# A change to a kernel

A Trainium2 kernel in raw Bass. Each change is traced through the code before it is run; then its result is given, and at the end why.

## The inputs

From the reference program:

~~~python
D_MODEL = 1024
BATCH = 1
SEQ = 256
DEPTH = 1
MLA_HEADS = 8
MLA_NOPE = 64
MLA_ROPE = 32
MLA_V = 64
MLA_QK = MLA_NOPE + MLA_ROPE
MLA_Q_RANK = 256
MLA_KV_RANK = 128
RET_HEADS = 4
RET_DK = 64
RET_DV = 128
CHUNK = 128
Q_BLOCK = 128
D_FF = 4 * D_MODEL
ROPE_BASE = 10000.0
EPS = 1e-5
MLA_WIDTH = MLA_HEADS * MLA_V
RET_WIDTH = RET_HEADS * RET_DV
MIX_WIDTH = MLA_WIDTH + RET_WIDTH
ALPHA = (2.0 * DEPTH) ** 0.25
BETA = (8.0 * DEPTH) ** -0.25
IN_SPLITS = (MLA_Q_RANK, MLA_KV_RANK, MLA_ROPE,
             RET_HEADS * RET_DK, RET_HEADS * RET_DK, RET_WIDTH, RET_WIDTH)
IN_WIDTH = sum(IN_SPLITS)
IN_OFFSETS = tuple(int(v) for v in np.cumsum(IN_SPLITS)[:-1])
N_META = 16
DN_HEADS = 4
DN_HEAD_DIM = 128
DN_WIDTH = DN_HEADS * DN_HEAD_DIM
DN_CONV = 4
DN_CHUNK = 64
SB_HEADS = 8
SB_HEAD_DIM = 64
SB_WIDTH = SB_HEADS * SB_HEAD_DIM
SB_BLOCK = 128
N_BRANCH = 2
IN_COLS = 4 * DN_WIDTH + 2 * DN_HEADS + 3 * SB_WIDTH + N_BRANCH * D_MODEL
COL_DN_V0 = 2 * DN_WIDTH
def setup_inputs(seed=0):
    out = dict(first_inputs(seed))
    for name, value in second_inputs(seed + 1).items():
        if name != "x":
            out[name + "_2"] = value
    return out
def setup_inputs(seed=0):
    import zlib
    import numpy as np
    out = dict(_drawn_inputs(seed))
    spreads = {}
    factors = {'b_ada': 5.507,
     'mla_q_norm': 8.0,
     'w_uq': 5.159,
     'mla_kv_norm': 8.0,
     'ret_gn_g': 8.0,
     'ret_gn_b': 33.669,
     'ln2_b': 2.765,
     'meta_tokens_2': 4.302,
     'b_gate_2': 8.0,
     'dn_a_log_2': 4.862,
     'dn_norm_g_2': 8.0,
     'ln1_b_2': 2.687,
     'router_group_b_2': 28.537,
     'router_expert_b_2': 32.023,
     'ln2_b_2': 2.852}
    for name, (base, spread) in spreads.items():
        noise = np.random.default_rng([zlib.crc32(name.encode()), seed]).standard_normal(out[name].shape)
        drawn = base * np.exp(spread * noise) if base else spread * noise
        out[name] = __import__('jax').numpy.asarray(drawn.astype(out[name].dtype))
    for name, factor in factors.items():
        out[name] = (out[name] * factor).astype(out[name].dtype)
    return out
~~~

## The kernel

This version passes the check below. Parts that the changes do not touch are left out, as marked.

~~~python
from collections import namedtuple
from contextlib import ExitStack
import numpy as np
import concourse.bass as bass
from concourse import mybir
ALU = mybir.AluOpType
ACT = mybir.ActivationFunctionType
AX = mybir.AxisListType.X
F32 = mybir.dt.float32
I32 = mybir.dt.int32
P = 128
DM = 1024
KD = DM // P
T = 2
NT = T * P
EPS = 1e-5
ALPHA = 2.0 ** 0.25
# ... lines 18 to 22 left out
RH, RDK, RDV = 4, 64, 128
# ... lines 24 to 27 left out
META = 16
# ... lines 29 to 43 left out
AT = chunk_plan()
FIXED = 6
BIG = 2
KNOWN = FIXED + 2
# ... lines 48 to 67 left out
FIXED_END = AT["experts"] + 3 * FIXED // 2 + KNOWN - FIXED
# ... lines 69 to 99 left out
def const_array():
# ... lines 101 to 109 left out
    lg = np.log(1.0 - 2.0 ** (-5.0 - np.arange(RH)))
    sc = RDK ** -0.5
# ... lines 112 to 144 left out
def build(nc, IN, out):
    ctx = ExitStack()
    with ctx:
# ... lines 148 to 161 left out
        S = namedtuple("Semaphores", names)(*[ctx.enter_context(nc.semaphore("s_" + n)) for n in names])
        landed = [S.landed0, S.landed1, S.landed2, S.landed3, S.landed4, S.landed5, S.landed6, S.landed7,
                  S.landed8, S.landed9, S.landed10]
        psum = ctx.enter_context(nc.psum_tensor("psum", [P, 8, 512], F32))
# ... lines 166 to 168 left out
        rowB = sb("rowB", [P, 2, 2, DM])
        gnB = sb("gnB", [P, 2, RH * RDV])
        X = sb("X", [P, T, DM])
        hT = sb("hT", [P, KD, L2])
# ... lines 173 to 182 left out
        def arena(off, *shape):
            n = int(np.prod(shape))
            assert off + n <= SCR, (off, n)
            a = scr[:, off:off + n]
            if len(shape) == 2:
                return a.rearrange("p (a b) -> p a b", b=shape[1])
            if len(shape) == 3:
                return a.rearrange("p (a b c) -> p a b c", b=shape[1], c=shape[2])
            return a
        stat = small[:, 0:24].rearrange("p (t n s) -> p t n s", t=2, s=6)
        mv = small[:, 24:28].rearrange("p (t s) -> p t s", s=2)
# ... lines 194 to 250 left out
        SK = scr[:, 16896:17664].rearrange("p (j n q) -> p j n q", j=2, n=3)
# ... lines 252 to 286 left out
        b_ = lambda n: psum[:, n, :]
# ... lines 288 to 295 left out
        def tr_count(i, t):
            return 2 * (i - 1) + t + 1
# ... lines 298 to 331 left out
        def group_wait(eng, g):
            if ends_chunk(g):
                eng.wait_ge(S.used, GROUPS[g][0] + 1)
            else:
                eng.wait_ge(S.g2_mm, EARLY + sum(not ends_chunk(n) for n in range(g + 1)))
        def tok(t):
            return slice(0, META) if t == 2 else slice(META + t * P, META + (t + 1) * P)
# ... lines 339 to 360 left out
        def zk_at(h):
            return psum[:, ZB[h % 4], 0:384]
        osT = arena(10276 + 5 * 1088, 4, NT)
# ... lines 364 to 369 stand in the diff
        side_before = EARLY - 1 + sum(not ends_chunk(g) for g in range(len(GROUPS)))
        def side_wait(eng, i):
            if i == 0:
                eng.wait_ge(S.g2_mm, EARLY)
            elif i % 4 == 3:
                eng.wait_ge(S.used, AT["dn_z"] + i // 4 + 1)
            else:
                eng.wait_ge(S.g2_mm, side_before + 3 * (i // 4) + i % 4 + 1)
        def pe_side(pe, mm, i, ks=range(KD)):
            n = AT["dn_z"] + i // 4
            if i % 4 == 0:
                landed_wait(pe, n)
            earlier = [j for j in range(i) if SIDE_BANK[j] == SIDE_BANK[i]]
            if earlier:
                pe.wait_ge(S.side_ev, earlier[-1] + 1)
            w = ring_at(n).rearrange("p (k n) -> p k n", k=KD)
            o = psum[:, SIDE_BANK[i], 0:NT]
            for k in ks:
                if i < 4:
                    last = mm(o, hT[:, k, tok(i // 2)], w[:, k, (i % 2) * NT:(i % 2 + 1) * NT],
# ... lines 390 to 393 left out
            if KD - 1 in ks:
                last.then_inc(S.used if i % 4 == 3 else S.g2_mm, 1)
        def act_side(act, i):
# ... lines 397 to 403 left out
            ins.then_inc(S.side_ev, 1)
        def pe_second(pe, mm, transposes, out_proj, raw_transposes, keep_warm):
            tr = nc.tensor.transpose
            landed_wait(pe, AT["sb_qkv"] + 2)
# ... lines 408 to 422 left out
            for g, (n, m, form) in enumerate(GROUPS):
                if g == 0 or ends_chunk(g - 1):
                    landed_wait(pe, n)
# ... lines 426 to 441 left out
                last.then_inc(S.used if ends_chunk(g) else S.g2_mm, 1)
# ... lines 443 to 467 left out
            for t, b in enumerate((3, 7, 4)):
                if t == 0:
                    pe.wait_ge(S.side_ev, 1)
# ... lines 471 to 476 left out
            pe.wait_ge(S.side_ev, 4)
# ... lines 478 to 484 left out
            pe.wait_ge(S.side_ev, 5)
# ... lines 486 to 514 left out
            pe.wait_ge(S.side_ev, 7)
# ... lines 516 to 521 left out
            pe.wait_ge(S.side_ev, 10)
# ... lines 523 to 535 left out
            pe.wait_ge(S.side_ev, 12)
# ... lines 537 to 640 left out
            pe.wait_ge(S.side_ev, 15)
# ... lines 642 to 670 left out
            pe.wait_ge(S.side_ev, 16)
# ... lines 672 to 690 left out
            def branch(i, m, o, src):
# ... lines 692 to 694 left out
                last.then_inc(S.br_mm if m < KD - 1 else S.used, 1)
            def delta_branch(m):
                if m == 0:
                    landed_wait(pe, AT["branch"])
                if m == 1:
                    pe.wait_ge(S.side_ev, N_SIDE)
# ... lines 701 to 713 left out
            pe.wait_ge(S.side_ev, 18)
# ... lines 715 to 735 left out
            landed_wait(pe, AT["branch"] + 1)
            for m in range(KD):
                branch(1, m, psum[:, ZB[m // 2], m % 2 * NT:(m % 2 + 1) * NT], osT)
            pe.wait_ge(S.rt_x, 2)
# ... lines 740 to 746 stand in the diff
            act.wait_ge(S.g2_mm, 1)
            sc.copy(sbv[:, 0, :], b_(6)).then_inc(S.g2_ev, 1)
            act_side(act, 0)
# ... lines 750 to 754 left out
            def evac(g):
                group_wait(act, g)
                b = psum[:, g % 4, :]
                if g < 12:
                    ins = sc.copy(raw[:, g, 3:3 + L2], b[:, 0:L2])
                elif g < 20:
                    ins = sc.activation(sbT[:, g - 12, :], b[:, 0:L2], ACT.Copy, scale=SD ** -0.5 if g < 16 else 1.0)
                elif g < 21:
                    ins = sc.copy(sbv[:, 1, :], b)
                else:
                    ins = sc.copy(sbvm[:, :, :].rearrange("p a d -> p (a d)"), b[:, 0:P])
                ins.then_inc(S.g2_ev, 1)
            def norm_roots(first):
                for i in range(first, first + 4):
# ... lines 769 to 807 left out
            sc.copy(M2[0:META, 1024:1088], psum[0:META, 5, 0:64]).then_inc(S.rd_a, 1)
# ... lines 809 to 818 left out
            sc.copy(x8(M6)[HIGH, :, HIGH], two(0)[HIGH, :, HIGH]).then_inc(S.rd_a, 1)
# ... lines 820 to 852 left out
            log_keep(1)
            act_side(act, 19)
            weights(1)
# ... lines 856 to 869 stand in the diff
            act_experts(act, link, ln_sqrt)
        def dve_second(dve, v, link, chain, residual, normalise, to_hT, proj_wait):
            for a in (ba, dN, kdN):
# ... lines 873 to 938 left out
            v.tensor_tensor(kdN[0:META, 2, :], psum[0:META, 6, META - 1:64:META], dN[0:META, 2, :],
                            ALU.subtract).then_inc(S.dnp, 1)
# ... lines 941 to 952 left out
            for t in range(3):
                r = slice(0, META) if t == 2 else slice(0, P)
                n = META if t == 2 else P
                src = psum[r, t, :].rearrange("p (h d) -> p h d", d=P)
# ... lines 957 to 986 left out
            for r, n in ((1, 3), (2, 6), (3, 8)):
# ... lines 988 to 990 left out
                if r == 2:
                    dve.wait_ge(S.side_ev, 4)
# ... lines 993 to 1070 left out
            def branch_wait(i, m):
                if m < KD - 1:
                    dve.wait_ge(S.br_mm, i * (KD - 1) + m + 1)
                else:
                    dve.wait_ge(S.used, AT["branch"] + i + 1)
            def delta_branch_out(m):
                branch_wait(0, m)
                v.tensor_tensor(mrg[:, m, :], psum[:, 7 if m % 2 == 0 else 3, 0:NT], gat[:, m, :], ALU.mult)\
# ... lines 1079 to 1087 left out
            dve.wait_ge(S.side_ev, 4 + KD)
# ... lines 1089 to 1093 left out
            z_evac(0)
            delta_branch_out(2)
            keep(1, 3)
            keep(1, 4)
# ... lines 1098 to 1108 stand in the diff
            last.then_inc(S.rt_x, 1)
            dve.wait_ge(S.side_ev, N_SIDE + 1)
            for q in range(4):
                branch_wait(1, 2 * q + 1)
                v.tensor_tensor(mtmp[:, q % 2], b_(ZB[q]).rearrange("p (a b) -> p a b", a=2),
                                gat[:, 8 + 2 * q:10 + 2 * q, :], ALU.mult).then_inc(S.mg, 1)
                dve.wait_ge(S.mg, KD + q + 1)
# ... lines 1116 to 1134 stand in the diff
            link(v.scalar_tensor_tensor(X[:, 1, :], X[:, 1, :], mv[:, 1, 0:1], rowB[:, 0, 0, :], ALU.subtract, ALU.mult))
            dve.wait_ge(S.ln_s, ln_count(5, 1))
            link(v.reciprocal(rstd[:, 1:2], sd[:, 1:2]))
            def shift_rows(half):
                f = slice(half * 512, (half + 1) * 512)
                return v.scalar_tensor_tensor(X[:, 1, f], X[:, 1, f], rstd[:, 1:2], rowB[:, 0, 1, f], ALU.mult, ALU.add)
            shift_rows(0).then_inc(S.xn, 1)
            dve_experts(dve, v, link, chain, shift_rows)
        def pool_tail(pool, link, affine, rows):
            pool.wait_ge(S.on, 1)
            pool.dma_start(Rw, IN["router_w"].rearrange("p (k n) -> p k n", k=KD)).then_inc(S.in_rt, 16)
            pool.dma_start(rb, IN["router_b"].partition_broadcast(P)).then_inc(S.in_rt, 16)
            pool.wait_ge(S.in_rt, 32)
            pool.wait_ge(S.zo, 2)
            nc.gpsimd.tensor_tensor(RwG, Rw, V("g3").unsqueeze(2).broadcast_to([P, KD, 36]), ALU.mult)
            nc.gpsimd.tensor_tensor(RwB, Rw, V("b3").unsqueeze(2).broadcast_to([P, KD, 36]), ALU.mult).then_inc(S.rt_x, 1)
            pool.wait_ge(S.mgd, 4)
            rows(4, 0, S.in_row0)
            pool.dma_start(gain_rows, IN["rows"][5].rearrange("a (b n) -> (a b) n", n=NT)).then_inc(S.in_row1, 16)
            pool.wait_ge(S.in_row0, 48)
            pool.wait_ge(S.xn_tr, tr_count(4, 0))
            link(nc.gpsimd.tensor_tensor(X[:, 0, :], X[:, 0, :], rowB[:, 0, 0, :], ALU.mult))
# ... lines 1157 to 1163 stand in the diff
            pool_experts(pool, link, affine)
        gain_rows = sm2[0:8, 128:128 + NT]
# ... lines 1166 to 1175 stand in the diff
            return arena(off, T, *shape)
        lg = rt(0, NG)
        every = arena(8, T * NG, EG)
        gmx, ohg, gex, gsum = rt(80, 1), rt(84, NG), rt(92, NG), rt(100, 1)
        oh1, oh2, both_oh = (arena(5504 + 64 * n, T * NG, EG) for n in range(3))
        m1, m2, tall = (arena(104 + 8 * n, T * NG, 1) for n in range(3))
# ... lines 1182 to 1220 left out
        yg = rowB[:, 0, 0, :]
# ... lines 1222 to 1224 left out
        first = arena(6688, T, P)
# ... lines 1226 to 1232 left out
        last_row = [arena(n, 512) for n in (0, 512, 1312, 5408)]
        extra_slot = [arena(6944 + CH * n, CH) for n in range(WHOLE - RING)]
        combB = arena(1824, 2, NT)
        eg_s = rowB[:, 0, 0, :].rearrange("p (a b) -> p a b", a=2)
# ... lines 1237 to 1259 stand in the diff
                last = mm(counts, C("ones"), mem[:, t, :], start=(t == 0), stop=(t == T - 1))
            last.then_inc(S.lg_mm, 1)
            mm(psum[:, 5, 0:NE], C("sbmul"), mem[:, 0, :], start=True, stop=True)
# ... lines 1263 to 1267 left out
            last.then_inc(S.lg_mm, 1)
            keep_warm(6, 2)
            def rank_products():
                pe.wait_ge(S.cmb, 3)
                mm(psum[0:1, 5, ORDER_AT:ORDER_AT + RANKED], C("num")[0:RANKED, 0:1], at_rank, start=True, stop=True)
                mm(psum[:, 5, RANKS_AT:RANKS_AT + RANKED], C("ones")[0:RANKED, :], rank_diag, start=True, stop=True)\
                    .then_inc(S.lg_mm, 1)
# ... lines 1275 to 1292 left out
        def pe_gathered(pe, mm, keep_warm, rank_products, last_gains):
# ... lines 1294 to 1304 left out
            def next_tokens():
# ... lines 1306 to 1308 left out
                last.then_inc(S.lg_mm, 1)
            def full_table():
# ... lines 1311 to 1313 left out
                last.then_inc(S.lg_mm, 1)
# ... lines 1315 to 1334 left out
            def gate_up(p):
                group = GROUPS_E[p]
                w = P // len(group)
                for e in group:
                    if GATE[e] != LAST_GATES[1]:
                        landed_wait(pe, GATE[e])
# ... lines 1341 to 1347 left out
                for k in range(KD):
                    if p == 0 and k == 4:
                        pe.wait_ge(S.xgv, 1)
                    if p == NP - 1 and k == KD // 2:
                        landed_wait(pe, LAST_GATES[1])
                    for i, e in enumerate(group):
                        last = mm(psum[i * w:(i + 1) * w, 2, :], xg[p % 2][:, k, i * w:(i + 1) * w],
                                  block_of(GATE[e], k), start=(k == 0), stop=(k == KD - 1))
                        if k == KD - 1:
                            last.then_inc(S.used, 1)
                    if p == 0 and k in (0, 1, 3, 5):
                        last.then_inc(S.lg_mm, 1)
# ... lines 1360 to 1389 left out
            def down(p, halves=(0, 1)):
                group = GROUPS_E[p]
                w = P // len(group)
                if p < NP - 1:
                    for e in group[::2]:
                        landed_wait(pe, DOWN[e])
# ... lines 1396 to 1398 left out
                for half in halves:
                    if p == NP - 1:
                        landed_wait(pe, DOWN[group[2 * half]])
                    for f in range(2):
                        for i, e in enumerate(group):
# ... lines 1404 to 1406 left out
                            if half == 1 and f == 1 and e % 2:
                                last.then_inc(S.used, 1)
# ... lines 1409 to 1430 left out
        def pe_dense(pe, mm):
# ... lines 1432 to 1435 left out
            last.then_inc(S.xn_tr, 1)
# ... lines 1437 to 1442 left out
            def down(s):
                e = TURNS[s]
                n = DOWN[e]
                landed_wait(pe, n)
                if e in GROUPS_E[-1]:
                    landed_wait(pe, n + 1 if e in GROUPS_E[-1][:2] else n - 1)
# ... lines 1449 to 1455 left out
                last.then_inc(S.used if e % 2 else S.d_mm, 1)
            def gate_up(s):
                e = TURNS[s]
                n = GATE[e]
                landed_wait(pe, n)
                if n == LAST_GATES[0]:
                    landed_wait(pe, LAST_GATES[1])
# ... lines 1463 to 1467 left out
                for i in range(2):
                    for f in range(2):
                        for k in range(KD):
# ... lines 1471 to 1473 left out
                            if s == 2 and i == f == k == 0:
                                last.then_inc(S.lg_mm, 5)
                last.then_inc(S.used, 1)
# ... lines 1477 to 1499 left out
        def gains_out(act, q):
            act.wait_ge(S.gains, q + 1)
            nc.scalar.copy(last_row[q], b_(3)).then_inc(S.gains_v, 1)
# ... lines 1503 to 1505 left out
        def act_gathered(act):
            def gathered(p):
                act.wait_ge(S.xg, p + 2 if p else 1)
                nc.scalar.copy(xg[p % 2][:, 0:4, :].rearrange("p k n -> p (k n)"), b_(0)).then_inc(S.xgv if p else S.eg, 1)
            gathered(0)
            for p in range(NP):
                act.wait_ge(S.used, GATE[GROUPS_E[p][-1]] + 1)
# ... lines 1513 to 1517 left out
                if p < NP - 1:
                    act.wait_ge(S.used, DOWN[GROUPS_E[p][-1]] + 1)
# ... lines 1520 to 1528 left out
        def act_dense(act):
            act.wait_ge(S.xn_tr, 10)
            nc.scalar.copy(hT[:, :, tok(1)], psum[:, 2:4, :].rearrange("p a (k n) -> p (a k) n", n=P)).then_inc(S.hT, 1)
            act.wait_ge(S.hrow, 32)
            for s, e in enumerate(TURNS):
# ... lines 1534 to 1536 left out
                nc.scalar.copy(combB[:, e % 2, :], psum[:, 2 * (e % 2), 0:NT]).then_inc(S.cB_ev, 1)
                act.wait_ge(S.used, GATE[e] + 1)
                nc.scalar.activation(eg_s[:, e % 2, :], b_(2 * (e % 2)), ACT.Silu).then_inc(S.eg, 1)
            for q in range(4):
                gains_out(act, q)
        def dve_experts(dve, v, link, chain, shift_rows):
# ... lines 1543 to 1550 stand in the diff
            link(v.scalar_tensor_tensor(by_tile[:, 1, :], raw_logits[:, NG:36], rstd[:, 1:2], shift[:, NG:36],
                                        ALU.mult, ALU.add))
            gl = lg[:, :, :]
            def group_choice():
                yield v.tensor_reduce(gmx, gl, AX, ALU.max)
                yield v.tensor_tensor(ohg, gl, gmx.broadcast_to([P, T, NG]), ALU.is_equal)
                yield v.tensor_tensor(ohg, ohg, C("tie", 0, NG).unsqueeze(1).broadcast_to([P, T, NG]), ALU.mult)
                yield v.tensor_reduce(tq, ohg, AX, ALU.max)
                yield v.tensor_tensor(ohg, ohg, tq.broadcast_to([P, T, NG]), ALU.is_equal)
                yield v.tensor_tensor(gex, gl, gmx.broadcast_to([P, T, NG]), ALU.subtract)
            def first_max(x, mx, oh, other):
# ... lines 1562 to 1564 left out
                link(v.tensor_tensor(oh, x, mx.broadcast_to([P, T * NG, EG]), ALU.is_equal))
                next(other, None)
                link(v.tensor_tensor(oh, oh, C("tie", 0, EG).unsqueeze(1).broadcast_to([P, T * NG, EG]), ALU.mult))
# ... lines 1568 to 1570 left out
                link(v.tensor_tensor(oh, oh, tall.broadcast_to([P, T * NG, EG]), ALU.is_equal))
# ... lines 1572 to 1580 left out
            v.tensor_tensor(mem[:, :, :].rearrange("p t (g e) -> p (t g) e", g=NG), both_oh,
                            in_group.broadcast_to([P, T * NG, EG]), ALU.mult).then_inc(S.cmb, 1)
# ... lines 1583 to 1599 left out
            dve.wait_ge(S.lg_mm, 4)
# ... lines 1601 to 1605 left out
            dve.wait_ge(S.lg_mm, 5)
# ... lines 1607 to 1640 left out
            dve.wait_ge(S.lg_mm, 6)
# ... lines 1642 to 1669 left out
            def mean_and_gain(t):
                link(half_stats(t, 1))
                v.bn_aggr(mv[:, t, :], stat[:, t, :, :].rearrange("p n s -> p (n s)")).then_inc(S.ln_v, 1)
                dve.wait_ge(S.ln_v, ln_count(6, t))
# ... lines 1674 to 1702 left out
        def dve_gathered(dve, v, choice_weights):
# ... lines 1704 to 1745 left out
            dve.wait_ge(S.lg_mm, 9)
# ... lines 1747 to 1755 left out
            def picks(p):
                shift = past[:, 12:16]
# ... lines 1758 to 1769 left out
            for p in range(NP):
# ... lines 1771 to 1777 left out
                if p >= 2:
                    dve.wait_ge(S.used, DOWN[GROUPS_E[p - 2][-1]] + 1)
                v.tensor_copy(turned[p % 2], psum[:, 3, 0:256]).then_inc(S.cTv, 1)
                if p == 0:
                    dve.wait_ge(S.lg_mm, 12)
# ... lines 1783 to 1788 left out
                dve.wait_ge(S.used, DOWN[GROUPS_E[p][-1]] + 1)
# ... lines 1790 to 1827 left out
        def pool_dense(pool):
            for s in range(NE):
                pool.wait_ge(S.eu, s + 1)
                pool.wait_ge(S.cB_ev, s + 1)
                if s >= 4:
                    if s % 2:
                        pool.wait_ge(S.used, DOWN[TURNS[s - 4]] + 1)
# ... lines 1835 to 1852 left out
        def ring_at(n):
            assert slots[n] < WHOLE
            return ring[:, slots[n], :] if slots[n] < RING else extra_slot[slots[n] - RING]
# ... lines 1856 to 1878 left out
        def landed_wait(eng, n):
            eng.wait_ge(landed[slots[n]], sum(16 * transfers(m) for m in range(n + 1) if slots[m] == slots[n]))
        @block.sync
        def _(sp):
            sp.dma_start(X[:, :, :], IN["x"].rearrange("(t p) d -> p t d", p=P)).then_inc(S.in_x, 16)
            sp.dma_start(C("ident"), IN["consts"][:, 0:P]).then_inc(S.in_cst, 16)
            sp.dma_start(crow, IN["c_row"]).then_inc(S.in_cst, 16)
            sp.dma_start(col[:, :], IN["cols"]).then_inc(S.in_col, 16)
# ... lines 1887 to 1891 left out
            def pieces():
                a, b = PIECED
                sp.wait_ge(S.perm, 1)
                first_gate, second_gate = expert(gate_of[a]), expert(gate_of[b])
                for i, (lo, hi) in enumerate(SLOT_PIECES):
                    if i < 4:
                        sp.wait_ge(S.lg_mm, (7, 8, 10, 11)[i])
                    else:
                        sp.wait_ge(S.used, AT["experts"] + 2)
# ... lines 1901 to 1903 left out
            def last_downs():
                numbers = [expert(e) for e in GROUPS_E[-1]]
                for half in range(2):
                    for e, number in zip(GROUPS_E[-1], numbers):
                        a = (e % 2) * (CH // 2) + half * (CH // 4)
                        sp.dma_start(ring_at(DOWN[e])[:, a:a + CH // 4],
                                     IN["downs"][bass.ds(number, 1), :, half * (CH // 4):(half + 1) * (CH // 4)])\
                            .then_inc(landed[slots[LAST_DOWN[half]]], 16)
            def last_gates():
                numbers = [expert(gate_of[n]) for n in LAST_GATES]
                for half in range(2):
                    f = slice(half * (CH // 2), (half + 1) * (CH // 2))
                    for n, number in zip(LAST_GATES, numbers):
                        sp.dma_start(ring_at(n)[:, f], IN["gates"][bass.ds(number, 1), :, f])\
                            .then_inc(landed[slots[LAST_GATES[half]]], 16)
            for n in LOADS:
# ... lines 1920 to 1923 left out
                if n == 2:
                    sp.dma_start(metaX, IN["meta"]).then_inc(S.in_meta, 16)
                earlier = [m for m in range(n) if slots[m] == slots[n]]
                if earlier:
                    sp.wait_ge(S.used, earlier[-1] + 1)
# ... lines 1929 to 1934 stand in the diff
                                sp.wait_ge(S.cmb, 1)
                            elif i == 2:
                                sp.wait_ge(S.affine, 4)
                                sp.wait_ge(S.afv, 1)
                            elif i == 3:
                                sp.wait_ge(S.perm, 1)
                        sp.dma_start(words, IN["stream"][n][:, a * 512:b * 512]).then_inc(landed[slots[n]], 16)
# ... lines 1942 to 1947 left out
                elif n in gate_of:
                    g = expert(gate_of[n])
                    for words, a, b in parts(n):
                        sp.dma_start(words, IN["gates"][bass.ds(g, 1), :, a * 512:b * 512]).then_inc(landed[slots[n]], 16)
# ... lines 1952 to 1964 left out
            for n in range(2 * T):
                t, f = n // 2, slice(n % 2 * 512, (n % 2 + 1) * 512)
                sp.wait_ge(S.xn, 10 + n + 1)
                sp.dma_start(out[t * P:(t + 1) * P, f], X[:, t, f]).then_inc(S.out_done, 16)
            sp.wait_ge(S.out_done, 16 * 2 * T)
        @block.gpsimd
        def _(pool):
            chain = [0]
            def link(ins):
                chain[0] += 1
                ins.then_inc(S.pool, 1)
                pool.wait_ge(S.pool, chain[0])
            def rows(i, buf, sem):
                pool.dma_start(rowB[:, buf, :, :], IN["rows"][i].partition_broadcast(P)).then_inc(sem, 16)
            pool.dma_start(posi[:, :], IN["pos"]).then_inc(S.in_pos, 16)
            landed_wait(pool, AT["head"])
            pool.dma_start(cst[:, P:], IN["consts"][:, P:]).then_inc(S.in_pos, 16)
            def affine(i, count):
                buf = i % 2
                pool.wait_ge((S.in_row0, S.in_row1)[buf], 16 * (i // 2 + 1))
                pool.wait_ge(S.xn_tr, tr_count(count, 1))
# ... lines 1986 to 1988 left out
                nc.gpsimd.tensor_tensor(X[:, :, :], X[:, :, :], b, ALU.add).then_inc(S.affine, 1)
            pool.wait_ge(S.used, 5)
# ... lines 1991 to 2024 left out
            pool.wait_ge(S.xn_tr, tr_count(2, 1))
            for n, op in enumerate((ALU.mult, ALU.add)):
                for m in range(KD):
                    f = slice(m * P, (m + 1) * P)
                    last = nc.gpsimd.tensor_tensor(X[:, :, f], X[:, :, f], rowB[:, 1, n:n + 1, f].broadcast_to([P, T, P]), op)
# ... lines 2030 to 2037 left out
        def _(pe):
# ... lines 2039 to 2043 left out
            def transposes(i, first=0, end=T):
                for t in range(first, end):
                    if i == 2 and t == 1:
                        ada(10)
                        pe.wait_ge(S.y_read, 1)
                        ada(11, 0, 5)
                    elif i not in (1, 4) and t == 1:
                        keep_warm(4, 3)
                    pe.wait_ge(S.xn, xn_count(i, t))
                    for k in range(KD):
# ... lines 2054 to 2078 stand in the diff
                last.then_inc(S.xn_tr, 1)
            def ada(c, first=0, end=KD):
                n = ada_chunk(c)
                if first == 0:
                    landed_wait(pe, n)
                w = ring_at(n).rearrange("p (k m q j) -> p k q m j", k=KD, m=4, q=4)
                for k in range(first, end):
# ... lines 2086 to 2089 left out
                if end == KD:
                    last.then_inc(S.used, 1)
# ... lines 2092 to 2097 left out
            def proj(k, c, t):
                a, b = PROJ[c]
                return mm(psum[:, 2 * c + t, 0:b - a], hT[:, k, tok(t)], ring_at(AT["head"] + k)[:, 2048 + a:2048 + b],
                          start=(k == 0), stop=(k == KD - 1))
            TAIL = 6
            for k in range(TAIL):
                landed_wait(pe, AT["head"] + k)
# ... lines 2105 to 2108 left out
                last.then_inc(S.used, 1)
            def proj_tail(c):
                for t in range(T):
                    for k in range(TAIL, KD):
                        if c == PROJ_ORDER[0] and t == 0:
                            landed_wait(pe, AT["head"] + k)
                        pe.wait_ge(S.hk, k + 1)
                        last = proj(k, c, t)
                        if c == PROJ_ORDER[-1] and t == 1:
                            last.then_inc(S.used, 1)
# ... lines 2119 to 2262 left out
            for half in range(2):
                landed_wait(pe, AT["w_out"] + half)
# ... lines 2265 to 2272 left out
            w_out(0, 0, b_(4)).then_inc(S.yh, 1)
            pe.wait_ge(S.mod_ev, 6)
            w_out(0, 1, b_(5)).then_inc(S.yh, 1)
            gate_rows(0, 16, 2)
            w_out(1, 0, b_(6)).then_inc(S.used, 1)
            w_out(1, 1, psum[:, 7, 0:256], slice(0, 256))
            transposes(2, 0, 1)
            w_out(1, 1, psum[:, 4, 0:256], slice(256, 512)).then_inc(S.used, 1)
            transposes(2, 1)
            ada(11, 5)
            def ff1(f):
                n = AT["ffn"]
                if f == 0:
                    landed_wait(pe, n)
# ... lines 2287 to 2295 left out
                last.then_inc(S.used if f == 3 else S.ff_mm, 1)
            def first_product(j, i, frees=False):
# ... lines 2298 to 2303 left out
                for k in range(4):
                    last = mm(psum[:, 0, at * P:(at + 1) * P], lhsT[:, k, :], rhs[:, k, :],
                              start=(k == 0), stop=(k == 3))
                    if k == 0 and frees:
                        last.then_inc(S.used, 1)
                return last
            def ff2(j, products):
                n = ff2_chunk(j // 2)
                landed_wait(pe, n)
# ... lines 2313 to 2316 left out
                S1, S2, S3, S4 = SK[:, j % 2, 0, :], SK[:, j % 2, 1, :], SK3[:, j % 8, :], SK[:, j % 2, 2, :]
                T1, T2, T3, T4 = TWK[j % 2][0], TWK[j % 2][1], TK[:, j % 8, 0, :], TK[:, j % 8, 1, :]
                for i in products:
# ... lines 2320 to 2323 left out
                    if j == FT // 2 - 1:
                        last.then_inc(S.yh, 1)
# ... lines 2326 to 2329 left out
            for j in range(FIRST, FT // 2):
# ... lines 2331 to 2333 left out
                landed_wait(pe, ff1_chunk(j // 2))
# ... lines 2335 to 2355 left out
                if j % 2:
                    last.then_inc(S.used, 1)
# ... lines 2358 to 2360 left out
            for i in (7, 4):
                for j in range(8, 16):
# ... lines 2363 to 2365 left out
                    if i == 7 and j == 8:
                        last.then_inc(S.used, 1)
            pe_second(pe, mm, transposes, out_proj, raw_transposes, keep_warm)
        @block.scalar
        def _(act):
            chain = [0]
            def link(ins):
                chain[0] += 1
                ins.then_inc(S.act, 1)
                act.wait_ge(S.act, chain[0])
            def ln_sqrt(i, t):
                act.wait_ge(S.ln_v, ln_count(i, t))
                nc.scalar.activation(sd[:, t:t + 1], mv[:, t, 1:2], ACT.Sqrt, bias=epsc).then_inc(S.ln_s, 1)
            def features(i, t, ks, A1, B1):
                act.wait_ge(S.xn_tr, tr_count(i, t))
# ... lines 2381 to 2394 left out
            for t in range(T):
                act.wait_ge(S.xn_tr, tr_count(1, t))
# ... lines 2397 to 2407 left out
            nc.scalar.activation(sd[0:META, 0:1], mv[0:META, 0, 1:2], ACT.Sqrt, bias=epsc[0:META]).then_inc(S.meta_s, 1)
# ... lines 2409 to 2414 left out
            nc.scalar.copy(rqk[:, 1, :], b_(3)).then_inc(S.pj_ev_a, 1)
            act.wait_ge(S.pj_mm, 4)
            nc.scalar.copy(pj[:, 1, :], psum[:, 1, 0:416]).then_inc(S.pj_ev_a, 1)
# ... lines 2418 to 2516 left out
        def _(dve):
            chain = [0]
            def link(ins):
                chain[0] += 1
                ins.then_inc(S.dve, 1)
                dve.wait_ge(S.dve, chain[0])
# ... lines 2523 to 2528 left out
            def normalise(i, t, rows=None):
                dve.wait_ge(S.ln_s, ln_count(i, t))
                link(v.reciprocal(rstd[:, t:t + 1], sd[:, t:t + 1]))
                if rows is None:
                    v.tensor_scalar(X[:, t, :], X[:, t, :], mv[:, t, 0:1], rstd[:, t:t + 1],
                                    ALU.subtract, ALU.mult).then_inc(S.xn, 1)
                else:
                    link(v.scalar_tensor_tensor(X[:, t, :], X[:, t, :], mv[:, t, 0:1], rows[:, 0, :],
                                                ALU.subtract, ALU.mult))
                    v.scalar_tensor_tensor(X[:, t, :], X[:, t, :], rstd[:, t:t + 1], rows[:, 1, :],
                                           ALU.mult, ALU.add).then_inc(S.xn, 1)
# ... lines 2540 to 2703 left out
            def residual(t, gate, y_wait, alpha=ALPHA):
                for half in range(2):
                    y_wait(t, half)
                    f = slice(half * 512, (half + 1) * 512)
                    y = b_(4 + 2 * t + half)
                    if gate is not None:
                        link(v.tensor_tensor(Sb2[:, t, f], y, gtB[:, gate, f], ALU.mult))
                        y = Sb2[:, t, f]
                    link(v.scalar_tensor_tensor(X[:, t, f], X[:, t, f], alpha, y, ALU.mult, ALU.add))
                    last = v.bn_stats(stat[:, t, half, :], X[:, t, f])
                link(last)
                v.bn_aggr(mv[:, t, :], stat[:, t, :, :].rearrange("p n s -> p (n s)")).then_inc(S.ln_v, 1)
            def proj_wait(name, count):
                def wait(t, half):
                    if t == 0:
                        dve.wait_ge(S.yh, count + half)
                    else:
                        dve.wait_ge(S.used, AT[name] + half + 1)
                return wait
# ... lines 2723 to 2774 left out
            def token_sums(j):
                dve.wait_ge(S.ff_sq, 2 * j + 2 if j < FIRST else 2 * FIRST + j - FIRST + 1)
                (a11, a21), (a12, a22) = [[fTr[:, (2 * j + k) % 16, h * P:(h + 1) * P] for h in range(2)] for k in range(2)]
                S1, S2, S3, S4 = SK[:, j % 2, 0, :], SK[:, j % 2, 1, :], SK3[:, j % 8, :], SK[:, j % 2, 2, :]
# ... lines 2779 to 2952 left out
~~~

## The check

Each version is built for the chip and then run in the instruction-level simulator with its race detector on. The run must end, and the outputs must be finite and agree with the reference within bounds. A version can fail by a data race, a semaphore race, a deadlock, NaN or inf, wrong values, a read of memory that it has not written, or a refusal by the build. The simulator fills memory that was never written with NaN and refuses most reads of bytes that still belong to an earlier tile.

## Change 1, to the kernel above

~~~diff
--- before.py
+++ after.py
@@ -364,6 +364,12 @@
         gat = rowB[:, :, :, :].rearrange("p a b d -> p (a b d)").rearrange("p (g n) -> p g n", n=NT)
         mrg = arena(0, 8, NT)
         mtmp = arena(12452, 2, 2, NT)
+        TA, TB = arena(2048, 4, 512), arena(4096, 4, 512)
+        S1, S2, S3, S4 = (hT[:, 4 * (n % 2):4 * (n % 2) + 4, META + P * (n // 2):META + P * (n // 2 + 1)] for n in range(4))
+        OUT_BANK = {1: 4, 2: 0, 6: 2, 5: 6, 3: 1, 7: 4, 4: 7}
+        upper = rowB[:, 1, 0, 0:512]
+        def w_half(half):
+            return ring_at(AT["w_out2"] + half).rearrange("p (k n) -> p k n", k=KD)
         SIDE_BANK = [7, 2, 0, 1, 5, 6, 3, 7, 6, 7, 6, 7, 6, 7, 6, 7, 3, 7, 3, 3]
         N_SIDE = 4 + 2 * KD
         RAW_FROM = 16
@@ -740,7 +746,7 @@
             pe.wait_ge(S.mg, KD)
             mm(psum[:, 3, 0:72], C("ones"), router_sums.rearrange("p a n -> p (a n)"), start=True, stop=True)\
                 .then_inc(S.lg_mm, 1)
-            out_proj("w_out2", mrg, 5, S.mgd)
+            out_proj()
             pe_experts(pe, mm, raw_transposes, keep_warm)
         def act_second(act, link, ln_sqrt, act_hT):
             sc = nc.scalar
@@ -856,14 +862,17 @@
             act.wait_ge(S.side_ev, N_SIDE)
             late = gat[:, RAW_FROM - 4:2 * KD, :]
             sc.activation(late, late, ACT.Sigmoid).then_inc(S.side_ev, 1)
+            act.wait_ge(S.mgd, 4)
+            act.wait_ge(S.yh, 10)
+            sc.copy(upper, b_(OUT_BANK[1])).then_inc(S.side_ev, 1)
             ln_sqrt(5, 0)
             act.wait_ge(S.xn_tr, tr_count(4, 0))
             for k in range(KD):
                 last = sc.activation(hT[:, k, tok(0)], psum[:, k // 4, (k % 4) * P:(k % 4 + 1) * P],
                                      ACT.Identity, bias=V("b3", k, k + 1), scale=V("g3", k, k + 1))
             last.then_inc(S.hT0, 1)
-            for half in range(2):
-                act.wait_ge(S.xn_tr, tr_count(4, 1) + half)
+            for half in (1, 0):
+                act.wait_ge(S.xn_tr, tr_count(4, 1) + 1 - half)
                 sc.copy(hT[:, 4 * half:4 * half + 4, tok(1)], b_(2 + half).rearrange("p (k n) -> p k n", n=P))\
                     .then_inc(S.hT, 1)
             ln_sqrt(5, 1)
@@ -1098,11 +1107,20 @@
             delta_branch_out(3)
             for j in range(4):
                 mask(1, j)
+            for half in range(2):
+                landed_wait(dve, AT["w_out2"] + half)
+            w0, w1 = w_half(0), w_half(1)
+            def first_sum(j):
+                return v.tensor_tensor(TA[:, j, :], w1[:, 2 * j, :], w0[:, 2 * j, :], ALU.subtract)
             delta_branch_out(4)
+            first_sum(0)
             delta_branch_out(5)
+            first_sum(1)
             delta_branch_out(6)
+            first_sum(2)
             z_evac(1)
             delta_branch_out(7)
+            link(first_sum(3))
             dve.wait_ge(S.rt_x, 1)
             for n, rows in enumerate((RwG, RwB)):
                 last = v.tensor_reduce(router_sums[:, n, :], rows.rearrange("p k n -> p n k"), AX, ALU.add)
@@ -1116,19 +1134,65 @@
                 v.tensor_tensor(mrg[:, 2 * q:2 * q + 2, :], mrg[:, 2 * q:2 * q + 2, :], mtmp[:, q % 2],
                                 ALU.add).then_inc(S.mgd, 1)
             dve.wait_ge(S.affine, 3)
-            residual(0, None, proj_wait("w_out2", 10))
-            normalise(5, 0)
+            dve.wait_ge(S.mgd, 4)
+            even, odd = mrg[:, 0::2, :], mrg[:, 1::2, :]
+            link(v.tensor_tensor(S1, even[:, :, P:NT], odd[:, :, P:NT], ALU.add))
+            link(v.tensor_tensor(S2, S1, even[:, :, 0:P], ALU.subtract))
+            def second_sum(j):
+                v.tensor_tensor(TB[:, j, :], w1[:, 2 * j + 1, :], TA[:, j, :], ALU.subtract).then_inc(S.mgd, 1)
+            def with_product(t, half, n, alpha=1.0):
+                f = slice(half * 512, (half + 1) * 512)
+                return v.scalar_tensor_tensor(X[:, t, f], X[:, t, f], alpha, b_(OUT_BANK[n]), ALU.mult, ALU.add)
+            def with_upper(t, half, alpha=ALPHA):
+                f = slice(half * 512, (half + 1) * 512)
+                return v.scalar_tensor_tensor(X[:, t, f], X[:, t, f], alpha, upper, ALU.mult, ALU.add)
+            def statistics(t, half):
+                return v.bn_stats(stat[:, t, half, :], X[:, t, half * 512:(half + 1) * 512])
+            def spread_of(t):
+                v.bn_aggr(mv[:, t, :], stat[:, t, :, :].rearrange("p n s -> p (n s)")).then_inc(S.ln_v, 1)
+            second_sum(0)
+            dve.wait_ge(S.yh, 10)
+            with_product(0, 0, 1, ALPHA).then_inc(S.mgd, 1)
+            for j in range(1, 4):
+                second_sum(j)
+            v.tensor_tensor(S4, odd[:, :, 0:P], S2, ALU.subtract).then_inc(S.mgd, 1)
+            v.tensor_tensor(S3, even[:, :, 0:P], even[:, :, P:NT], ALU.subtract).then_inc(S.mgd, 1)
             dve.wait_ge(S.lg_mm, 1)
             v.tensor_scalar(less_mean, psum[:, 3, 0:36], -1.0, None, ALU.mult)
-            link(v.tensor_tensor(shift, psum[:, 3, 36:72], rb, ALU.add))
-            for half in range(2):
-                f = slice(half * 512, (half + 1) * 512)
-                dve.wait_ge(S.used, AT["w_out2"] + half + 1)
-                v.scalar_tensor_tensor(X[:, 1, f], X[:, 1, f], ALPHA, b_(6 + half), ALU.mult, ALU.add).then_inc(S.y_read, 1)
-                dve.wait_ge(S.y_read, half + 2)
-                last = v.bn_stats(stat[:, 1, half, :], X[:, 1, f])
-            link(last)
-            v.bn_aggr(mv[:, 1, :], stat[:, 1, :, :].rearrange("p n s -> p (n s)")).then_inc(S.ln_v, 1)
+            v.tensor_tensor(shift, psum[:, 3, 36:72], rb, ALU.add)
+            dve.wait_ge(S.mgd, 11)
+            dve.wait_ge(S.yh, 11)
+            link(with_product(0, 0, 2))
+            statistics(0, 0)
+            dve.wait_ge(S.yh, 12)
+            dve.wait_ge(S.side_ev, N_SIDE + 2)
+            v.tensor_tensor(upper, upper, b_(OUT_BANK[6]), ALU.add).then_inc(S.mgd, 1)
+            for j in range(4):
+                last = v.tensor_tensor(TB[:, j, :], w0[:, 2 * j + 1, :], TB[:, j, :], ALU.subtract)
+            last.then_inc(S.mgd, 1)
+            dve.wait_ge(S.yh, 13)
+            for j in range(4):
+                v.tensor_tensor(TA[:, j, :], w1[:, 2 * j + 1, :], w1[:, 2 * j, :], ALU.subtract).then_inc(S.mgd, 1)
+            dve.wait_ge(S.mgd, 17)
+            link(with_upper(0, 1))
+            link(with_product(0, 1, 5))
+            dve.wait_ge(S.yh, 14)
+            link(with_product(0, 1, 3))
+            link(statistics(0, 1))
+            spread_of(0)
+            with_product(1, 1, 5, ALPHA)
+            normalise(5, 0)
+            dve.wait_ge(S.yh, 15)
+            link(v.tensor_tensor(upper, upper, b_(OUT_BANK[7]), ALU.add))
+            with_upper(1, 1, 1.0).then_inc(S.y_read, 1)
+            with_upper(1, 0)
+            dve.wait_ge(S.y_read, 2)
+            link(statistics(1, 1))
+            dve.wait_ge(S.yh, 16)
+            with_product(1, 0, 4).then_inc(S.y_read, 1)
+            dve.wait_ge(S.y_read, 3)
+            link(statistics(1, 0))
+            spread_of(1)
             dve.wait_ge(S.ln_v, ln_count(5, 1))
             dve.wait_ge(S.in_row0, 48)
             dve.wait_ge(S.xn_tr, tr_count(4, 1) + 1)
@@ -1157,7 +1221,7 @@
             nc.gpsimd.tensor_tensor(X[:, 0, :], X[:, 0, :], rowB[:, 0, 1, :], ALU.add).then_inc(S.affine, 1)
             pool.wait_ge(S.affine, 4)
             pool.dma_start(hrows[0:P], X[:, 0, :]).then_inc(S.hrow, 16)
-            pool.wait_ge(S.used, AT["w_out2"] + 2)
+            pool.wait_ge(S.lg_mm, 3)
             link(nc.gpsimd.memset(xr[0], 0.0))
             pool.wait_ge(S.afv, 1)
             pool.dma_start(hrows[P:NT], X[:, 1, :]).then_inc(S.hrow, 16)
@@ -1166,10 +1230,10 @@
         lay = gnB[:, :, :].rearrange("p a b -> p (a b)")
         Rw = lay[:, 0:288].rearrange("p (k n) -> p k n", k=KD)
         rb = lay[:, 288:324]
-        RwG, RwB = (arena(4896 + 288 * n, KD, 36) for n in range(2))
-        router_sums = arena(5480, 2, 36)
-        less_mean, shift = arena(5700, 36), arena(5736, 36)
-        raw_logits = arena(5780, 36)
+        RwG, RwB = (arena(6180 + 288 * n, KD, 36) for n in range(2))
+        router_sums = arena(6756, 2, 36)
+        less_mean, shift = arena(6828, 36), arena(6864, 36)
+        raw_logits = arena(6900, 36)
         alpha_i = sm2[:, 0:128]
         NG, EG = 4, NE // 4
         def rt(off, *shape):
@@ -1237,23 +1301,23 @@
         eh_s = eg_s
         hid = arena(4896, 4, 512)
         def pe_experts(pe, mm, raw_transposes, keep_warm):
-            def logits(t, ks):
+            def logits(t, ks, first, final):
                 for k in ks:
                     if t == 0:
-                        last = mm(psum[:, 5, 0:36], hT[:, k, tok(0)], Rw[:, k, :], start=(k == 0), stop=(k == KD - 1))
+                        last = mm(psum[:, 1, 0:36], hT[:, k, tok(0)], Rw[:, k, :], start=(k == first), stop=(k == final))
                     else:
-                        last = mm(psum[:, 4, 0:36], hT[:, k, tok(1)], RwG[:, k, :], start=(k == 0), stop=(k == KD - 1))
-                if KD - 1 in ks:
+                        last = mm(psum[:, 4, 0:36], hT[:, k, tok(1)], RwG[:, k, :], start=(k == first), stop=(k == final))
+                if final in ks:
                     last.then_inc(S.lg_mm, 1)
             pe.wait_ge(S.in_rt, 32)
             pe.wait_ge(S.hT0, 3)
-            logits(0, range(4))
-            raw_transposes(1)
-            logits(0, range(4, KD))
+            logits(0, range(4), 0, 7)
+            raw_transposes(0)
+            logits(0, range(4, KD), 0, 7)
             pe.wait_ge(S.hT, 5)
-            logits(1, range(4))
+            logits(1, range(4, KD), 4, 3)
             pe.wait_ge(S.hT, 6)
-            logits(1, range(4, KD))
+            logits(1, range(4), 4, 3)
             keep_warm(6, 5)
             pe.wait_ge(S.cmb, 1)
             for t in range(T):
@@ -1543,8 +1607,8 @@
             dve.wait_ge(S.lg_mm, 2)
             dve.wait_ge(S.in_rt, 32)
             by_tile = every.rearrange("p (t g) e -> p t (g e)", t=T)
-            v.tensor_tensor(lg[:, 0, :], psum[:, 5, 0:NG], rb[:, 0:NG], ALU.add)
-            v.tensor_tensor(by_tile[:, 0, :], psum[:, 5, NG:36], rb[:, NG:36], ALU.add)
+            v.tensor_tensor(lg[:, 0, :], psum[:, 1, 0:NG], rb[:, 0:NG], ALU.add)
+            v.tensor_tensor(by_tile[:, 0, :], psum[:, 1, NG:36], rb[:, NG:36], ALU.add)
             dve.wait_ge(S.lg_mm, 3)
             link(v.scalar_tensor_tensor(raw_logits, less_mean, mv[:, 1, 0:1], psum[:, 4, 0:36], ALU.mult, ALU.add))
             v.scalar_tensor_tensor(lg[:, 1, :], raw_logits[:, 0:NG], rstd[:, 1:2], shift[:, 0:NG], ALU.mult, ALU.add)
@@ -1929,6 +1993,8 @@
                 if n == AT["experts"] + RING - 1:
                     sp.wait_ge(S.mgd, 4)
                 if n < FIXED_END:
+                    if n == FIXED_END - 2:
+                        sp.wait_ge(S.y_read, 3)
                     for i, (words, a, b) in enumerate(parts(n)):
                         if n == FIXED_END - 1:
                             if i == 1:
@@ -2054,25 +2120,31 @@
                         last = nc.tensor.transpose(psum[:, 2 * t + k // 4, (k % 4) * P:(k % 4 + 1) * P],
                                                    X[:, t, k * P:(k + 1) * P], C("ident"))
                     last.then_inc(S.xn_tr, 1)
-            def out_proj(name, src, norm, pairs):
+            def out_product(n, left, right, ready=None):
+                for j in range(4):
+                    if ready:
+                        pe.wait_ge(S.mgd, ready[j])
+                    last = mm(b_(OUT_BANK[n]), left(j), right(j), start=(j == 0), stop=(j == 3))
+                    if n == 7 and j < 2:
+                        last.then_inc(S.used, 1)
+                    if n == 4 and j == 0:
+                        transposes(5, 0, 1)
+                    if n == 4 and j == 2:
+                        raw_transposes(1)
+                last.then_inc(S.yh, 1)
+            def out_proj():
                 for half in range(2):
-                    landed_wait(pe, AT[name] + half)
-                for t in range(T):
-                    for half in range(2):
-                        last_one = t == 1 and half == 1
-                        if last_one:
-                            transposes(norm, 0, 1)
-                        w = ring_at(AT[name] + half).rearrange("p (k n) -> p k n", k=KD)
-                        for k in range(KD):
-                            if t == 0 and half == 0 and k % 2 == 0:
-                                pe.wait_ge(pairs, k // 2 + 1)
-                            if last_one and k == 4:
-                                raw_transposes(0)
-                            last = mm(b_(4 + 2 * t + half), src[:, k, t * P:(t + 1) * P], w[:, k, :],
-                                      start=(k == 0), stop=(k == KD - 1))
-                        last.then_inc(S.yh if t == 0 else S.used, 1)
+                    landed_wait(pe, AT["w_out2"] + half)
+                w0, w1 = w_half(0), w_half(1)
+                out_product(1, lambda j: mrg[:, 2 * j, 0:P], lambda j: w0[:, 2 * j, :], (1, 2, 3, 4))
+                out_product(2, lambda j: mrg[:, 2 * j + 1, 0:P], lambda j: w0[:, 2 * j + 1, :])
+                out_product(6, lambda j: S2[:, j, :], lambda j: TB[:, j, :], (5, 7, 8, 9))
+                out_product(5, lambda j: S1[:, j, :], lambda j: TA[:, j, :])
+                out_product(3, lambda j: S4[:, j, :], lambda j: w1[:, 2 * j + 1, :], (10, 10, 10, 10))
+                out_product(7, lambda j: S3[:, j, :], lambda j: TA[:, j, :], (14, 15, 16, 17))
+                out_product(4, lambda j: mrg[:, 2 * j + 1, P:NT], lambda j: TB[:, j, :])
             def raw_transposes(half):
-                pe.wait_ge(S.y_read, half + 2)
+                pe.wait_ge(S.y_read, 3 - half)
                 for k in range(4 * half, 4 * half + 4):
                     last = nc.tensor.transpose(psum[:, 2 + half, (k % 4) * P:(k % 4 + 1) * P],
                                                X[:, 1, k * P:(k + 1) * P], C("ident"))
~~~

### Trace

1. The diff, in order.
   - Names: TA at 2048..4096, TB at 4096..6144, S1..S4 as quarters of hT, OUT_BANK, `upper` in rowB.
   - PE calls a new `out_proj()`.
   - ACT copies bank 4 into `upper`. It also visits half 1 before half 0.
   - DVE adds `first_sum` among the branch outputs, then the whole combination chain.
   - Pool waits `lg_mm` 3 where it waited on `used`.
   - RwG, RwB, router_sums, less_mean, shift and raw_logits move to 6180..6936.
   - `logits` changes its k order, and t=0 goes to bank 1.
   - SP waits `y_read` 3 at FIXED_END-2.
   - Seven products replace the four old ones. `raw_transposes` waits `3 - half`.

2. Is the algebra right? Let A11, A12 be even and odd k of token tile 0, and A21, A22 those of tile 1. B11, B21 are w0 even and odd; B12, B22 are w1 even and odd. TA = B12-B11, and TB = B22-TA. S1 = A21+A22, S2 = S1-A11, S4 = A12-S2, S3 = A11-A21. TB later becomes B21-TB, the negated last factor, and TA becomes B22-B12. X(0,0) gets P1+P2. X(0,1) gets P1+P6+P5+P3. X(1,1) gets P5+P1+P6+P7. X(1,0) gets P1+P6+P7+P4 with P4 already negated. ALPHA enters each quarter once: `with_upper(1, 1, 1.0)` follows `with_product(1, 1, 5, ALPHA)`. The values are right.

3. Do the `mgd` counts fit? After the q loop the value is 4. `second_sum(0)` gives 5, `with_product(0,0,1)` 6, sums 1..3 give 7, 8, 9, S4 10, S3 11, `upper += P6` 12, the TB rewrite 13, the TA rewrites 14..17. P6 waits (5,7,8,9), P3 waits 10, P7 waits 14..17. All meet their producers. P5 has no wait of its own, but S1 and TA were linked before 5.

4. `yh` stood at 9, since the old residual waited 10 and 11. P1, P2, P6, P5, P3, P7, P4 give 10..16. TB is rewritten after 12, when P6 has read it; TA after 13, when P5 has. Both hold.

5. Can the crossed waits lock? P4 j=0 is followed by `transposes(5, 0, 1)`, which needs `xn` from `normalise(5, 0)`. DVE reaches that after `yh` 14, before its wait for 15. `raw_transposes(1)` after j=2 needs `y_read` 2, which needs `yh` 15, from P7, already issued. `raw_transposes(0)` needs `y_read` 3, hence `yh` 16, and stands after P4. ACT needs `xn_tr` 7, then 8 for half 1, then 9 for half 0. No cycle.

6. Banks. P7 reuses bank 4: it waits `mgd` 14, which follows DVE's own read and its `side_ev` N_SIDE+2 wait, so ACT's copy is finished. Tile 0 transposes go to banks 0 and 1 after P2 and P3 were consumed. Raw transposes go to bank 3, whose router sums DVE has read, and to bank 2 after P6 was read. `logits(0)` writes bank 1 after `hT0` 3. `logits(1)` writes bank 4 after P7 was consumed. Its k order 4..7, 0..3 starts at 4 and stops at 3.

7. ACT `sc.copy(upper, b_(OUT_BANK[1]))` and DVE `with_product(0, 0, 1, ALPHA)` both wait `yh` 10 and both read bank 4. Nothing orders them. The Trainium skill's PSUM page says two engines reading one bank and quadrant together collide on the chip. The accesses are reads of the same settled bytes, so no value depends on their order for a detector of conflicting accesses. Whether the simulator counts two reads as a bank conflict cannot be settled from the code; this stays a risk.

8. hT as S1..S4: k 0..3 and 4..7 of tile 0, then of tile 1. ACT overwrites tile 0 after `xn_tr` 7, behind P6 and P5. Half 1 (S4) is overwritten after P3, half 0 (S3) after P7. Earlier side products have been drained through `side_ev`.

9. `upper` is flat 2048..2560 of rowB, gat groups 8 and 9, last read for q=0. ACT waits `mgd` 4. Pool's row load touches buffer 0 only. Closed.

10. Are the weights released too soon? P7 j=0 raises `used` with `mgd` at least 14, when w0's last reader (13) is done. P7 j=1 raises it again at `mgd` 15, while DVE may still read `w1[:, 4..7, :]` for TA j=2 and 3. The reload of that slot needs a later wait. FIXED_END-2 is AT["experts"]+9, and SP waits `y_read` 3 there. The slot plan is left out. Eleven `landed` semaphores, the `mgd` 4 wait at RING-1 and mtmp inside the second extra slot fit eight ring slots plus two extra. That puts w0's reload at +8 and w1's at +9, behind the wait. On that plan the early release is harmless.

11. DVE neighbours. The VectorE page measured stale data in a dependent read on one engine with no semaphore between. `first_sum(3)`, S1 and S2 are linked. `with_product(0,0,2)` stands behind `mgd` 11. X(0,1) is linked at each update. `with_product(1,1,5)` precedes the link inside `normalise`. `with_upper(1,0)` precedes the linked `statistics(1,1)`. `shift` lost its link, but later links precede its reader. Statistics are linked before each `spread_of`.

12. Moved buffers end at 6936, below extra slot 6944, and clear TB's end at 6144. `first` at 6688 and `hid` at 4896 overlap them; `hid` belongs to expert work after routing, and the writes of `first` are left out. Earlier tenants of 2048..4096 and of 6180..6936 are left out too. Pool's memset after `lg_mm` 3 is later than before and feeds nothing PE needs for it.

13. Forecast. Arithmetic, counts and bank reuse close. The riskiest new access is DVE's late read of w1 after the second `used` increment, closed by `sp.wait_ge(S.y_read, 3)` under the fitted slot plan. The paired bank 4 reads and the unseen arena tenants remain as risks, chiefly of a data race. A pass is the more likely result.

Verdict before the run: it passes the check (chance of passing: 69 in 100).

### Result

The version failed with a data race.

~~~text
PsumBankConflict: PSUM bank conflict (core 0): Activation READ(psum) and the earlier DVE READ(psum) both use PSUM bank 4, partitions 0-31, and nothing orders them: the earlier instruction is DVE instruction #791 and engine Activation is only synchronized with DVE instructions through #787.
Prior Instruction I-8311 : DVE TensorScalarPtr wait:S[s_yh]>=10 out=[dt.float32@X_set:[[2048, 128], [1, 512]]] in=[dt.float32@X_set:[[2048, 128], [1, 512]], 1.189207115002721, dt.float32@psum_set+2048:[[4096, 128], [1, 512]]] op0=AluOpType.mult reverse0=False op1=AluOpType.add reverse1=False apply_transpose=False is_tensor_scalar_addr=False is_scalar_tensor_tensor=True is_tensor_tensor_scan=False negate_second_output=False  update:S[s_mgd]++1
Current Instruction I-6604 : ACT TensorCopy wait:S[s_yh]>=10 out=[dt.float32@rowB_set+2048:[[4096, 128], [1, 512]]] in=[dt.float32@psum_set+2048:[[4096, 128], [1, 512]]]  update:S[s_side_ev]++1
~~~

## Trying a fix

Step 7 found this: DVE #791 is `with_product(0, 0, 1, ALPHA)`, and ACT's copy into `upper` is ordered only through #787, the fourth `mgd` increment. The products's own increment makes `mgd` 6, so ACT must wait for 6. No other printed pair of reads needs it.

~~~diff
--- before.py
+++ after.py
@@ -863,5 +863,5 @@
             late = gat[:, RAW_FROM - 4:2 * KD, :]
             sc.activation(late, late, ACT.Sigmoid).then_inc(S.side_ev, 1)
-            act.wait_ge(S.mgd, 4)
+            act.wait_ge(S.mgd, 6)
             act.wait_ge(S.yh, 10)
             sc.copy(upper, b_(OUT_BANK[1])).then_inc(S.side_ev, 1)
~~~

Count 6 includes DVE's bank 4 read, and the earlier count 4 that frees `upper`. DVE needs nothing from ACT between counts 4 and 6; its next `side_ev` wait comes later, so no cycle forms. P7 still waits for `mgd` 14, behind the copy. The left-out slot plan and arena tenants could hold a second race hidden by this one, but the printed counts and banks agree, so a pass is likelier. Chance of passing: 80 in 100.

The patched version failed with a data race.

~~~text
RaceCondition: Single-core race (core 0)
WRITE(ring) without proper synchronization with prior op READ(ring) which is DVE instruction #808, but this WRITE is only synchronized with DVE instructions through #807. The current op is SDMA packets on HWDGE queue of SP (qSPDynamicHW) engines 0,1,2,3,4,5,6,7,8,9,10,11,12,13,14,15 (#62 on engine 0).
Prior Instruction I-8335 : DVE TensorTensor out=[dt.float32@scr_set+3072:[[23328, 128], [1, 512]]] in=[dt.float32@ring_set+10752:[[20480, 128], [1, 512]], dt.float32@ring_set+10240:[[20480, 128], [1, 512]]] op=AluOpType.subtract  update:S[s_mgd]++1
[cut]
~~~

### A second try, on top of the first

The bank 4 fault is gone; another one it hid now shows. Counting on from #791, #802 to #805 rewrite TB and #806 to #809 are the TA rewrites, `mgd` 14 to 17. So #808, writing scr 3072, is j=2 and reads `w1[:, 5, :]` and `w1[:, 4, :]`. The ordering ends at #807, which is `mgd` 15, the wait of P7's j=1 matmul; that matmul raises `used` for w1 under `if n == 7 and j < 2`. Step 10 saw this early release but trusted its guessed slot plan: the reload is evidently issued before SP's `y_read` 3 wait. The release must follow `mgd` 17. P4's j=0 matmul stands behind P7's j=3 wait for 17, and carries no other increment. w0's release behind `mgd` 14 is sound, since #805 was its last reader. The message is cut after the prior instruction.

~~~diff
--- before.py
+++ after.py
@@ -2126,5 +2126,5 @@
                         pe.wait_ge(S.mgd, ready[j])
                     last = mm(b_(OUT_BANK[n]), left(j), right(j), start=(j == 0), stop=(j == 3))
-                    if n == 7 and j < 2:
+                    if j == 0 and n in (7, 4):
                         last.then_inc(S.used, 1)
                     if n == 4 and j == 0:
~~~

The w1 release now comes from P4's first matmul, behind `mgd` 17, so all four DVE reads and P3's reads precede the reload. Two `used` increments remain in the same order, and P4's first matmul needs no new load, so neither a count nor a cycle changes. What remains is a further hidden race in the moved arena buffers or the left-out slot plan; a pass is still likelier. Chance of passing: 77 in 100.

The patched version passed the check.

The pass confirms that both patches together cure the two reported races; no run tested the second alone, and the patched version was not run on a chip. The bank 4 edit gives up the overlap of the two reads. w1's release comes one matmul later than P7's j=3, which already waits for `mgd` 17. That the reload precedes SP's `y_read` 3 wait is inferred from the second message, since the slot plan is left out.

## Why change 1 failed

Two rules decide this. By the Trainium skill's PSUM page, two engines on one bank and quadrant must be ordered, reads against reads included. Before the change, in the printed lines, DVE alone read the output products, so no second reader needed ordering. The kernel could go wrong on a chip too: the page measures overlapping ScalarE and VectorE reads raising `PSUM_COLLISION` and mostly returning wrong data. Whether these two reads would overlap in time on a chip was not tested.

The second rule is that the reload of a ring slot must be ordered after the last read by any engine, through the increment that frees the slot or through another wait. SP takes `used` as leave to overwrite the weights. The old `out_proj` raised it from the last matmul of a product, and only PE read these weights, so queue order sufficed. The change made DVE a reader as well. A PE increment covers DVE's reads only if PE has first waited for them, and at P7's j=1 it had waited for only two of the last four sums that read `w1`, the TA rewrites.

The trace in hindsight. Step 7 went wrong. It found the exact pair and wrote "Nothing orders them", then played it down with "no value depends on their order for a detector of conflicting accesses". That treated a bank conflict as an ordinary read/write race, though the PSUM page it cited says that reads against reads collide. The check section does not name bank conflicts, but the first result counts one as a data race. Two equal `yh` 10 waits and the late `side_ev` wait showed the fault before the run. Step 13 then counted it as a mere risk.

Step 10 found the second fault and let it go on a guessed slot plan. Its first finding holds: the second `used` increment can follow `mgd` 15 while DVE still reads `w1` for j = 2 and 3. The second run refutes its conclusion that the release is harmless, because a ring write was not ordered after the j = 2 read, as it would have been behind `sp.wait_ge(S.y_read, 3)`. The guess of eight ring slots is false as well: the second message gives a ring row of 20480 elements, which is five slots of `KD` times 512. Step 13 repeated the false conclusion when it called the late read of `w1` closed. An early release seen in printed lines should weigh more than a wait whose cover rests on lines left out.

To carry over. When a change lets ScalarE and VectorE both read one PSUM bank after the same semaphore value, look for a wait that puts one read after the other's completion; two reads of settled data still conflict by bank and quadrant. When it gives a buffer a new reader, check that the increment that frees the buffer follows that engine's last read, or that the overwrite waits for that read in another way.
